# A change to a kernel

A Trainium2 kernel in Tile. Each change is traced through the code before it is run; then its result is given, and at the end why.

## The inputs

From the reference program:

~~~python
D_MODEL = 1024
BATCH = 1
SEQ = 1024
DEPTH = 1
GRID_W = 64
CTX_LEN = 256
N_MIXERS = 3
NORM_EPS = 1e-6
MOD_CHUNKS = 6
SHORT_CONV_WIDTH = 4
SHORT_CONV_PAD = (2, 1)
LRU_WIDTH = 1280
LRU_BLOCKS = 10
LRU_BLOCK = LRU_WIDTH // LRU_BLOCKS
RG_C = 8.0
HGRN_HEAD_DIM = 128
HGRN_HEADS = D_MODEL // HGRN_HEAD_DIM
HGRN_CHUNK = 32
SSD_INNER = 2 * D_MODEL
SSD_HEAD_DIM = 64
SSD_HEADS = SSD_INNER // SSD_HEAD_DIM
SSD_GROUPS = 8
SSD_HPG = SSD_HEADS // SSD_GROUPS
SSD_STATE = 128
SSD_BC = SSD_GROUPS * SSD_STATE
SSD_CONV_DIM = SSD_INNER + 2 * SSD_BC
SSD_CHUNK = 64
FFN_HIDDEN = 2816
FFN_CONV = 3
kernel_name = 'hybrid_rglru_hgrn2_ssd_convffn_dit'
~~~

The reference program's inputs, by name, type and shape:

~~~text
x: float32 [1, 1024, 1024]
c: float32 [1, 1024]
ctx: float32 [1, 256, 1024]
c_ctx: float32 [1024]
mod_w: float32 [1, 1024, 6144]
mod_b: float32 [1, 6144]
ffn_w_up: float32 [1, 1024, 5632]
ffn_conv_w: float32 [1, 3, 3, 5632]
ffn_conv_b: float32 [1, 5632]
ffn_w_down: float32 [1, 2816, 1024]
lru_w_in: float32 [1, 1024, 2560]
lru_conv_w: float32 [1, 4, 1280]
lru_conv_b: float32 [1, 1280]
lru_gate_w: float32 [1, 2, 2, 10, 128, 128]
lru_gate_b: float32 [1, 2, 2, 10, 128]
lru_lambda: float32 [1, 2, 1280]
lru_w_out: float32 [1, 1280, 1024]
hgrn_lb_logits: float32 [1, 2, 1024]
hgrn_w_in: float32 [0, 1024, 5120]
hgrn_norm_w: float32 [0, 128]
hgrn_w_out: float32 [0, 1024, 1024]
ssd_w_in: float32 [0, 1024, 6208]
ssd_conv_w: float32 [0, 4, 4096]
ssd_conv_b: float32 [0, 4096]
ssd_dt_bias: float32 [0, 2, 32]
ssd_a_log: float32 [0, 2, 32]
ssd_d: float32 [0, 32]
ssd_norm_w: float32 [0, 2048]
ssd_w_out: float32 [0, 2048, 1024]
final_norm_w: float32 [1024]
~~~

## The kernel

This version passes the check below.

~~~python
import itertools
from contextlib import ExitStack
import numpy as np
import concourse.bacc as bacc
import concourse.bass as bass
import concourse.tile as tile
from concourse import mybir
from concourse.masks import make_identity
from concourse._compat import with_exitstack
F32 = mybir.dt.float32
F32R = mybir.dt.float32r
AF = mybir.ActivationFunctionType
ALU = mybir.AluOpType
ENG = mybir.EngineType
PSUM = bass.MemoryType.PSUM
NOSYNC = mybir.DependencyInfo(mybir.DependencyClass.NoSync, mybir.DependencyReason.DATA)
P = 128
D = 1024
KD = D // P
CTX = 256
LAT = 1024
NTOK = CTX + LAT
LRU = 1280
NCH = LRU // P
FH = 2816
NF = FH // P
EPS = 1e-6
GW = 64
ROWS = LAT // GW
CHUNKS = ((0, 512), (512, 512), (1024, 256))
ON_PE = {(k, 0) for k in range(8)} | {(0, 1), (1, 1), (2, 1), (7, 1)}
PE_GAPS = {(3, 1): ((0, 0),), (4, 0): ((0, 1),), (4, 1): ((1, 0),)}
PE_NEXT = ((1, 1), (2, 0), (2, 1))
PE_STEPS = ((3, 0), (4, 0), (5, 0), (6, 0), (7, 0), (7, 1))
HF_DVE = {5, 6, 7}
REP = 16
XSPLIT = ((0, 512), (512, 1024), (1024, NTOK))
XLO_POOL = set()
HS_POOL = 0
MRAW = 5
GROUPS = tuple((j, j + 1) for j in range(0, NF, 2))
DOWN_LAST = {40: 3, 41: 1, 42: 2, 43: 3}
ON_ACT = {(9, 0), (9, 1)}
GL_POOL = set(range(2, 20))
C_CW = 0
C_CB = C_CW + 4 * NCH
C_GB = C_CB + NCH
C_LAM = C_GB + 4 * NCH
C_FW = C_LAM + 2 * NCH
C_FB = C_FW + 9 * 2 * NF
C_MB = C_FB + 2 * NF
C_C = C_MB + 6 * KD
NPAR = C_C + 2 * KD
@with_exitstack
def tile_kernel(ctx: ExitStack, tc: tile.TileContext, x, cx, par, mod_b, mod1, mod2, wyx, gw, w_out, w_up, w_down, fw, out):
    nc = tc.nc
    V, S, G, T = nc.vector, nc.scalar, nc.gpsimd, nc.tensor
    act = S.activation
    load = nc.sync.dma_start
    last = [None]
    def ordered(ins):
        if last[0] is not None:
            tc.add_manual_dep(ins.ins, last[0], NOSYNC, reason="table sets")
        last[0] = ins.ins.name
        return ins
    def pool(name, bufs=1, side=None, **kw):
        return tc.alloc_tile_pool(name=name, bufs=bufs, side=side, reuse_waits="tile", **kw)
    def lo_part(eng, lo, src, hi):
        eng.tensor_tensor(lo, src, hi.bitcast(F32), op=ALU.subtract)
    def mm(o, w, r, start, stop):
        T.matmul(o, w, r, start=start, stop=stop)
    const = ctx.enter_context(tc.tile_pool(name="const", bufs=1))
    ident = const.tile([P, P], F32, name="ident")
    make_identity(nc, ident)
    ones = const.tile([P, P], F32, name="ones")
    V.memset(ones, 1.0)
    ones_r = const.tile([P, P], F32R, name="ones_r")
    V.tensor_copy(ones_r, ones)
    pr = const.tile([P, NPAR], F32, name="pr")
    load(pr, par)
    silu_c = const.tile([P, KD, 2], F32, name="silu_c")
    V.tensor_scalar(pr[:, C_MB + KD:C_MB + 2 * KD], pr[:, C_MB + KD:C_MB + 2 * KD], 1.0, None, op0=ALU.add)
    md1 = const.tile([P, KD, 2, 2], F32, name="md1")
    eps = const.tile([P, 1], F32, name="eps")
    V.memset(eps, EPS)
    meps = const.tile([P, 1], F32, name="meps")
    V.memset(meps, -0.5 * EPS)
    stat = const.tile([P, 4, 26], F32, name="stat")
    def rstd_est(ss, nv, rs, src, junk):
        if src is not None:
            act(junk, src, AF.Square, accum_out=ss, scale=D ** -0.5)
        ordered(act(rs, ss, AF.Abs_reciprocal_sqrt, bias=eps))
        act(nv, ss, AF.Identity, bias=meps, scale=-0.5)
    def rstd_step(nv, rs, t):
        V.scalar_tensor_tensor(t, rs, rs, nv, op0=ALU.mult, op1=ALU.mult)
        V.scalar_tensor_tensor(rs, t, 1.5, rs, op0=ALU.add, op1=ALU.mult)
    dr = ctx.enter_context(tc.tile_pool(name="dr", bufs=1, space=bass.MemoryType.DRAM))
    gp = pool("gp", side="right")
    g1 = gp.tile([P, D], F32, name="g1")
    g2 = gp.tile([P, D], F32, name="g2")
    rp = pool("rp", side="right")
    sh2 = rp.tile([P, D], F32, name="sh2")
    sc2 = rp.tile([P, D], F32, name="sc2")
    hp = pool("h", side="right")
    hh, hl = {}, {}
    def h_tile(d, k, name):
        d[k] = hp.tile([P, NTOK], F32R, tag=f"{name}{k}", name=f"{name}{k}")
    def h_place(name):
        return hp.tile([P, NTOK], F32, tag=name, name="ld")[:, :D]
    wp = pool("w")
    ps_x = pool("ps_x", side="right", space=PSUM)
    ps_b = pool("ps_b", bufs=5, space=PSUM)
    def bank():
        return ps_b.tile([P, 512], F32, tag="pb", name="pb")
    def split(raw, lo_eng):
        wh = wp.tile([P, KD, P], F32R, tag="wh", name="wh", bufs=3)
        wl = wp.tile([P, KD, P], F32R, tag="wl", name="wl", bufs=3)
        S.copy(wh, raw)
        lo_part(lo_eng, wl, raw, wh)
        return wh, wl
    def load_weight(n):
        raw = wp.tile([P, KD, P], F32, tag="raw", name="raw", bufs=2)
        load(raw, wyx[n].rearrange("p (k m) -> p k m", k=KD))
        return raw
    def weight(n, lo_eng):
        return split(load_weight(n), lo_eng)
    def k_high(outs, spans, w, k):
        for i, ws in enumerate(w):
            for o, (a, n) in zip(outs, spans):
                mm(o, ws[:, k], hh[k][:, a:a + n], k == 0 and i == 0, False)
    def k_low(outs, spans, w, k):
        for o, (a, n) in zip(outs, spans):
            mm(o, w[0][:, k], hl[k][:, a:a + n], False, k == KD - 1)
    def k_step(outs, spans, w, k):
        wh, wl = w
        for o, (a, n) in zip(outs, spans):
            mm(o, wh[:, k], hh[k][:, a:a + n], k == 0, False)
            mm(o, wh[:, k], hl[k][:, a:a + n], False, False)
        for o, (a, n) in zip(outs, spans):
            mm(o, wl[:, k], hh[k][:, a:a + n], False, k == KD - 1)
    YS = ((CTX, 512), (CTX + 512, 512))
    def x_outs():
        xp = ps_x.tile([P, 1536], F32, tag="xp", name="xp")
        return xp, [xp[:, a:a + n] for a, n in CHUNKS]
    p0 = pool("p0")
    xT = p0.tile([P, KD, NTOK], F32, name="xT")
    def head_load(place, src):
        t = p0.tile([P, D], F32, tag="ld", name="ld", bufs=8) if place is None else h_place(place)
        load(t, src)
        return t
    def x_load(i):
        return head_load({8: "hh7", 9: "hh6"}.get(i), cx[i * P:(i + 1) * P] if i < 2 else x[(i - 2) * P:(i - 1) * P])
    def mod_load(k, s):
        mr[k, s] = head_load(None if s else f"hl{k}", mod1[k, :, s * D:(s + 1) * D])
    def mod_b1(k, s):
        return pr[:, C_MB + s * KD + k:C_MB + s * KD + k + 1]
    def mod_pe(k, s):
        i = 2 * k + s
        pm = pm_all[:, 2 * REP * i:2 * REP * (i + 1)]
        for kk in range(KD):
            mm(pm.rearrange("p (r v) -> p r v", v=2), mr[k, s][:, kk * P:(kk + 1) * P], silu_c[:, kk].unsqueeze(1).to_broadcast([P, REP, 2]), kk == 0, kk == KD - 1)
        pms[k, s] = pm
    def mod_dve(k, s):
        for v, row in enumerate((sh2, sc2)):
            V.scalar_tensor_tensor(junk, mr[k, s], 1.0, row, op0=ALU.mult, op1=ALU.mult, accum_out=md1[:, k, s, v:v + 1])
        V.tensor_scalar(md1[:, k, s], md1[:, k, s], mod_b1(k, s), None, op0=ALU.add)
    def modulate(k):
        for s in range(2):
            if (k, s) in ON_PE:
                act(md1[:, k, s], pms.pop((k, s))[:, :2], AF.Identity, bias=mod_b1(k, s))
        hf = xT[:, k]
        for v, t in ((1, slice(0, CTX)), (0, slice(CTX, NTOK))):
            shift, scale = (md1[:, k, s, v:v + 1] for s in range(2))
            if k in HF_DVE:
                V.tensor_scalar(hf[:, t], hf[:, t], scale, shift, op0=ALU.mult, op1=ALU.add)
            else:
                act(hf[:, t], hf[:, t], AF.Identity, bias=shift, scale=scale)
        if k:
            h_tile(hh, k, "hh")
        last[0] = S.copy(hh[k], hf).ins.name
    def low(k):
        h_tile(hl, k, "hl")
        lo_part(V, hl[k], xT[:, k], hh[k])
    def evac(p):
        for j, pts in zip((2 * p, 2 * p + 1), tps.pop(p)):
            for q, pt in enumerate(pts):
                o, pv = xT[:, 4 * q:4 * q + 4, j * P:(j + 1) * P], pt.rearrange("p (a b) -> p a b", a=4)
                (V.tensor_copy if j % 2 or q else S.copy)(o, pv)
                yield
    mr, pms, tps = {}, {}, {}
    with tc.manual_schedule(engines={ENG.PE, ENG.DVE, ENG.Activation}):
        act(silu_c, pr[:, C_C:].rearrange("p (t k) -> p k t", t=2), AF.Silu)
        act(stat[:, 0, :1], eps, AF.Abs_reciprocal_sqrt)
        xts = [x_load(j) for j in range(NTOK // P)]
        w_x = load_weight(NCH)
        mod_load(0, 0)
        h_tile(hh, 0, "hh")
        bp, _ = x_outs()
        bcs = [bp[:, :512], bp[:, 512:1024], bp[:, 1024:], bank()]
        for i, pb in enumerate(bcs):
            v, q = divmod(i, 2)
            for k in range(4):
                dg = xT[:, i, k * P:(k + 1) * P]
                V.tensor_scalar(dg, ident, silu_c[:, 4 * q + k, v:v + 1], None, op0=ALU.mult)
                mm(pb[:, k * P:(k + 1) * P], ones, dg, True, True)
        pm_all = bank()
        for p in range(5):
            ev = evac(p - 1) if p else iter(())
            ss, nv, rs, tm = (stat[:, j, 2 * p:2 * p + 2] for j in range(4))
            for j in range(2):
                act(hh[0][:, :D], xts[2 * p + j], AF.Square, accum_out=ss[:, j:j + 1], scale=D ** -0.5)
            ordered(act(rs, ss, AF.Abs_reciprocal_sqrt, bias=eps))
            next(ev, None)
            V.tensor_scalar(nv, ss, -0.5, -0.5 * EPS, op0=ALU.mult, op1=ALU.add)
            V.tensor_tensor(tm, rs, rs, op=ALU.mult)
            V.tensor_tensor(tm, tm, nv, op=ALU.mult)
            V.scalar_tensor_tensor(rs, tm, 1.5, rs, op0=ALU.add, op1=ALU.mult)
            tps[p] = []
            for a in range(2):
                j = 2 * p + a
                for block in PE_GAPS.get((p, a), ()):
                    mod_pe(*block)
                xt = xts[j]
                if a:
                    G.tensor_tensor(xt, xt, rs[:, a:a + 1].to_broadcast([P, D]), op=ALU.mult)
                else:
                    V.tensor_scalar(xt, xt, rs[:, a:a + 1], None, op0=ALU.mult)
                pts = [bank(), bank()]
                for k in range(KD):
                    T.transpose(pts[k // 4][:, k % 4 * P:(k % 4 + 1) * P], xt[:, k * P:(k + 1) * P], ident)
                tps[p].append(pts)
                if j < KD:
                    mod_load(j, 1)
                if j + 1 < KD:
                    mod_load(j + 1, 0)
                next(ev, None)
            for _ in ev:
                pass
            if p == 1:
                for i, pb in enumerate(bcs):
                    (S.copy if i < 2 else V.tensor_copy)((sh2, sc2)[i // 2][:, i % 2 * 512:i % 2 * 512 + 512], pb)
        w_y = load_weight(0)
        junk = h_place("hh7")
        w_x = split(w_x, V)
        for _ in evac(4):
            pass
        for block in PE_NEXT:
            mod_pe(*block)
        blocks = iter(PE_STEPS)
        sums = iter([(k, s) for k in range(KD) for s in range(2) if (k, s) not in ON_PE])
        def mod_next():
            block = next(sums, None)
            if block:
                mod_dve(*block)
        mod_next()
        modulate(0)
        low(0)
        xp, xo0 = x_outs()
        y0 = [bank(), bank()]
        ks = iter(range(KD))
        def y_step(n):
            for k in itertools.islice(ks, n):
                k_step(y0[:1], YS[:1], w_y, k)
        for k in range(KD):
            if k + 1 < KD:
                modulate(k + 1)
            mod_next()
            if k == 4:
                w_y = split(w_y, V)
            if k + 1 < KD:
                low(k + 1)
            k_high(xo0, CHUNKS, w_x, k)
            block = next(blocks, None)
            if block:
                mod_pe(*block)
            else:
                y_step(2)
            k_low(xo0, CHUNKS, w_x, k)
        y_step(KD)
        for k in range(KD):
            k_step(y0[1:], YS[1:], w_y, k)
    p0.release()
    gwp = pool("gwp")
    wk = pool("wk")
    mp = pool("mp")
    def mod_steps():
        for n, c in mods:
            acc = mp.tile([P, 512], F32, tag="macc", name="macc")
            G.memset(acc, 0.0)
            cols = n * D + c
            load(acc[0:1], mod_b[:, cols + 2 * D:cols + 2 * D + 512])
            yield
            for kk in range(KD):
                r = mp.tile([P, 512], F32, tag="mraw", name="mraw", bufs=MRAW)
                load(r, mod2[kk * P:(kk + 1) * P, cols:cols + 512])
                V.scalar_tensor_tensor(acc, r, silu_c[:, kk, 0:1], acc, op0=ALU.mult, op1=ALU.add)
                if kk == KD - 1:
                    full.append((n, c, acc))
                yield
    def mod_hi():
        if not full:
            return None
        n, c, acc = full.pop(0)
        ah = mp.tile([P, 512], F32R, tag="mraw", name="mah", bufs=MRAW)
        al = mp.tile([P, 512], F32R, tag="mraw", name="mal", bufs=MRAW)
        S.copy(ah, acc)
        return n, c, acc, ah, al
    def mod_lo(m):
        if m:
            n, c, acc, ah, al = m
            lo_part(V, al, acc, ah)
    def mod_sum(m):
        if not m:
            return None
        n, c, acc, ah, al = m
        pb = bank()
        mm(pb, ones_r, ah, True, False)
        mm(pb, ones_r, al, False, True)
        return n, c, pb
    def mod_done(m):
        if not m:
            return
        n, c, pb = m
        dst = (g1, sh2, sc2, g2)[n]
        V.tensor_scalar(dst[:, c:c + 512], pb, float(n == 2), None, op0=ALU.add)
    full = []
    mods = [(n, c) for n in range(4) for c in (0, 512)]
    rgd = dr.tile([NCH - 2, P, LAT], F32, name="rgd")
    rgd2 = [dr.tile([P, LAT], F32, name=f"rgd{t}") for t in (NCH - 2, NCH - 1)]
    def gate_weight(t):
        raw = wp.tile([P, 4, P], F32, tag="raw", name="raw", bufs=2)
        load(raw, gw[t].rearrange("p (k m) -> p k m", k=4))
        wh = gwp.tile([P, 4, P], F32R, tag="gh", name="gwh")
        wl = gwp.tile([P, 4, P], F32R, tag="gl", name="gwl")
        S.copy(wh, raw)
        lo_part(G, wl, raw, wh)
        return wh, wl
    def y_done(yb):
        gy = wk.tile([P, LAT], F32, tag="gy", name="gy", bufs=2)
        for q in range(2):
            ordered(act(gy[:, q * 512:(q + 1) * 512], yb[q], AF.Gelu_apprx_tanh))
        return gy
    def y_half(yb, q, w):
        for k in range(KD):
            k_step(yb[q:q + 1], YS[q:q + 1], w, k)
    def conv_centre(t, xp):
        xc = wk.tile([P, NTOK], F32, tag="xc", name="xc")
        act(xc, xp[:, :NTOK], AF.Identity, bias=pr[:, C_CB + t:C_CB + t + 1], scale=pr[:, C_CW + t * 4 + 2:C_CW + t * 4 + 3])
        return xc
    def conv_taps(t, xp, xc):
        for tap in (0, 1, 3):
            s = tap - 2
            for a, b in ((0, CTX), (CTX, NTOK)):
                oa, ob = max(a, a - s), min(b, b - s)
                V.scalar_tensor_tensor(xc[:, oa:ob], xp[:, oa + s:ob + s], pr[:, C_CW + t * 4 + tap:C_CW + t * 4 + tap + 1], xc[:, oa:ob], op0=ALU.mult, op1=ALU.add)
    def conv_split(xc):
        xh = wk.tile([P, NTOK], F32R, tag="xh", name="xh")
        xl = wk.tile([P, NTOK], F32R, tag="xl", name="xl")
        for i, (a, b) in enumerate(XSPLIT):
            S.copy(xh[:, a:b], xc[:, a:b])
            lo_part(G if i in XLO_POOL else V, xl[:, a:b], xc[:, a:b], xh[:, a:b])
        return xc, xh, xl
    def gate_mm(xs, w, d, g):
        _, xh, xl = xs
        wh, wl = w
        j = 2 * d + g
        bs = [bank() for _ in CHUNKS]
        for b, (a, n) in zip(bs, CHUNKS):
            mm(b[:, :n], wh[:, j], xh[:, a:a + n], True, False)
            mm(b[:, :n], wh[:, j], xl[:, a:a + n], False, False)
            mm(b[:, :n], wl[:, j], xh[:, a:a + n], False, True)
        return bs
    def gate_sig(t, d, g, bs):
        j = 2 * d + g
        gb = pr[:, C_GB + j * NCH + t:C_GB + j * NCH + t + 1]
        dst = wk.tile([P, NTOK], F32, tag="rb"[g], name="rb"[g], bufs=(3, 2)[g])
        for b, (a, n) in zip(bs, CHUNKS):
            o = dst[:, a:a + n] if g == 0 else b[:, :n]
            ordered(act(o, b[:, :n], AF.Sigmoid, bias=gb))
        return dst
    def gate_mul(dst, bs, xc):
        for b, (a, n) in zip(bs, CHUNKS):
            V.tensor_tensor(dst[:, a:a + n], b[:, :n], xc[:, a:a + n], op=ALU.mult)
    def decay_a(t, d, r, a):
        c = d * NCH + t
        ordered(act(a, r, AF.Exp, scale=sp[:, 4, c:c + 1]))
    def decay_b(t, d, r):
        c = d * NCH + t
        ordered(act(r, r, AF.Tanh, scale=sp[:, 5, c:c + 1]))
    def decay(t, d, r):
        a = wk.tile([P, NTOK], F32, tag="a", name="a", bufs=2)
        decay_a(t, d, r, a)
        decay_b(t, d, r)
        return a
    def recur(d, a, r, b):
        recur_in(a, r, b)
        recur_scan(d, a, b)
    def recur_in(a, r, b):
        V.scalar_tensor_tensor(r, a, 1.0, r, op0=ALU.add, op1=ALU.mult)
        V.tensor_tensor(b, b, r, op=ALU.mult)
    def recur_scan(d, a, b):
        if d == 0:
            V.tensor_tensor_scan(a, a, b, 0.0, op0=ALU.mult, op1=ALU.add)
        else:
            V.tensor_tensor_scan(a[:, CTX - 1::-1], a[:, CTX - 1::-1], b[:, CTX - 1::-1], 0.0, op0=ALU.mult, op1=ALU.add)
            V.tensor_tensor_scan(a[:, NTOK - 1:CTX - 1:-1], a[:, NTOK - 1:CTX - 1:-1], b[:, NTOK - 1:CTX - 1:-1], a[:, 0:1], op0=ALU.mult, op1=ALU.add)
    def both(a_t, r):
        hs = r[:, :LAT]
        V.tensor_tensor(hs, a_t[0][:, CTX:], a_t[1][:, CTX:], op=ALU.add)
        return hs
    def gated(t, hs, gy):
        (G if t < HS_POOL else V).tensor_tensor(hs, hs, gy, op=ALU.mult)
        load(rgd[t] if t < NCH - 2 else rgd2[t - NCH + 2], hs)
    wpairs, wraw = {}, {}
    op = None
    def wo_load(c, m):
        wraw[c, m] = wp.tile([P, 2, 512], F32, tag="raw", name="wor", bufs=2)
        load(wraw[c, m], w_out[2 * m * P:(2 * m + 2) * P, c * 512:(c + 1) * 512].rearrange("(k p) n -> p k n", p=P))
    def wo_split(pl, c, m, lo):
        raw = wraw.pop((c, m))
        wh = pl.tile([P, 2, 512], F32R, tag="wh", name="woh", bufs={id(wp): 3, id(op): 2}[id(pl)])
        wl = pl.tile([P, 2, 512], F32R, tag="wl", name="wol", bufs={id(wp): 3, id(op): 2}[id(pl)])
        S.copy(wh, raw)
        lo_part(lo, wl, raw, wh)
        wpairs[c, m] = wh, wl
    def wo_pair(pl, c, m, lo=G):
        wo_load(c, m)
        wo_split(pl, c, m, lo)
    def rg_load(pl, i, bufs):
        m = NCH if pl is op else NCH - 2
        gh, gl = (pl.tile([P, m, P], F32R, tag=n, name=n, bufs=bufs)[:, :NCH - 2] for n in ("rgh", "rgl"))
        raw = (opa if i == 0 else op if i % 2 else op0).tile([P, NCH - 2, P], F32, tag="rgr", name="rgr")
        load(raw, rgd[:, :, i * P:(i + 1) * P].rearrange("t p n -> p t n"))
        return gh, gl, raw
    def rg_all(i):
        gh = op.tile([P, NCH, P], F32R, tag="rgh", name="rgh", bufs=2)
        gl = op.tile([P, NCH, P], F32R, tag="rgl", name="rgl", bufs=2)
        raw = op.tile([P, NCH - 2, P], F32, tag="rgr", name="rgr")
        r2 = op.tile([P, 2, P], F32, tag="rg2", name="rg2", bufs=2)
        cols = slice(i * P, (i + 1) * P)
        load(raw, rgd[:, :, cols].rearrange("t p n -> p t n"))
        for j in range(2):
            load(r2[:, j], rgd2[j][:, cols])
        rgs[i] = gh, gl, raw, r2
    def rg_split(i):
        gh, gl, raw, r2 = rgs[i]
        S.copy(gh[:, :NCH - 2], raw)
        S.copy(gh[:, NCH - 2:], r2)
        lo_part(V, gl[:, :NCH - 2], raw, gh[:, :NCH - 2])
        lo_part(V, gl[:, NCH - 2:], r2, gh[:, NCH - 2:])
    def out_mm(pb, c, i, ks):
        for k in ks:
            wh, wl = wpairs[c, k // 2]
            if c == 0 and k >= NCH - 2:
                gh, gl = (r[:, i * P:(i + 1) * P] for r in last2[k])
            else:
                gh, gl = (r[:, k] for r in rgs[i][:2])
            mm(pb, gh, wh[:, k % 2], k == 0, False)
            mm(pb, gl, wh[:, k % 2], False, False)
            mm(pb, gh, wl[:, k % 2], False, k == NCH - 1)
    NL = 2 * NCH
    lam = pr[:, C_LAM:C_LAM + NL]
    sp = const.tile([P, 6, NL], F32, name="sp")
    def exp_lambda():
        ordered(act(sp[:, 0], lam, AF.Abs))
        ordered(act(sp[:, 0], sp[:, 0], AF.Exp, scale=-1.0))
    def softplus_lambda():
        V.tensor_scalar(sp[:, 1], sp[:, 0], 2.0, None, op0=ALU.add)
        V.reciprocal(sp[:, 1], sp[:, 1])
        V.tensor_tensor(sp[:, 1], sp[:, 1], sp[:, 0], op=ALU.mult)
        V.tensor_tensor(sp[:, 2], sp[:, 1], sp[:, 1], op=ALU.mult)
        V.memset(sp[:, 3], 1.0 / 19.0)
        for n in (17, 15, 13, 11, 9, 7, 5, 3, 1):
            V.tensor_tensor(sp[:, 3], sp[:, 3], sp[:, 2], op=ALU.mult)
            V.tensor_scalar(sp[:, 3], sp[:, 3], 1.0 / n, None, op0=ALU.add)
        V.scalar_tensor_tensor(sp[:, 3], sp[:, 3], 2.0, sp[:, 1], op0=ALU.mult, op1=ALU.mult)
        V.tensor_scalar(sp[:, 0], lam, -1.0, 0.0, op0=ALU.mult, op1=ALU.max)
        V.tensor_tensor(sp[:, 3], sp[:, 3], sp[:, 0], op=ALU.add)
        V.tensor_scalar(sp[:, 4], sp[:, 3], -8.0, None, op0=ALU.mult)
        V.tensor_scalar(sp[:, 5], sp[:, 3], 4.0, None, op0=ALU.mult)
    with tc.manual_schedule(engines={ENG.PE, ENG.DVE, ENG.Activation, ENG.Pool}):
        exp_lambda()
        xc = conv_centre(0, xp)
        wg = gate_weight(0)
        wx = weight(NCH + 1, G)
        conv_taps(0, xp, xc)
        gy = wk.tile([P, LAT], F32, tag="gy", name="gy", bufs=2)
        ordered(act(gy[:, :512], y0[0], AF.Gelu_apprx_tanh))
        xs = conv_split(xc)
        softplus_lambda()
        ordered(act(gy[:, 512:], y0[1], AF.Gelu_apprx_tanh))
        wy = weight(1, G)
        prev = None
        steps = mod_steps()
        def gate(d, g):
            bs = gate_mm(xs, wg, d, g)
            (r_t, b_t)[g][d] = dst = gate_sig(t, d, g, bs)
            return dst, bs
        def mod(n):
            for _ in range(n):
                next(steps, None)
        for t in range(NCH - 1):
            r_t, b_t = {}, {}
            xp, xo = x_outs()
            ks = iter(range(KD))
            def x_steps(n):
                for _ in range(n):
                    k_step(xo, CHUNKS, wx, next(ks))
            gate(0, 0)
            x_steps(1)
            if prev:
                recur_in(prev[1][0], prev[2][0], prev[3][0])
                recur_scan(0, prev[1][0], prev[3][0])
                mod(1)
            i0 = gate(0, 1)
            mh = mod_hi()
            if prev:
                recur_in(prev[1][1], prev[2][1], prev[3][1])
            gate_mul(*i0, xs[0])
            x_steps(2)
            gate(1, 0)
            if prev:
                recur_scan(1, prev[1][1], prev[3][1])
            mod_lo(mh)
            if prev:
                hs = both(prev[1], prev[2][1])
                gated(prev[0], hs, prev[4])
            x_steps(1)
            i1 = gate(1, 1)
            pm = mod_sum(mh)
            mod(3)
            wg = gate_weight(t + 1)
            wx_next = weight(NCH + t + 2, G) if t < NCH - 2 else wo_pair(wp, 0, 0)
            gate_mul(*i1, xs[0])
            mod_done(pm)
            if t == NCH - 2:
                assert not full and next(steps, 0) == 0
                mp.release()
                opa = pool("opa")
                rg0 = rg_load(opa, 0, 1)
            x_steps(4)
            a_t = {d: wk.tile([P, NTOK], F32, tag="a", name="a", bufs=2) for d in range(2)}
            decay_a(t, 0, r_t[0], a_t[0])
            decay_b(t, 0, r_t[0])
            decay_a(t, 1, r_t[1], a_t[1])
            mod(4)
            xc = conv_centre(t + 1, xp)
            decay_b(t, 1, r_t[1])
            if t == NCH - 2:
                S.copy(rg0[0], rg0[2])
                lo_part(G, rg0[1], rg0[2], rg0[0])
            wy_next = weight(t + 2, G) if t < NCH - 2 else wo_pair(wp, 0, 1)
            conv_taps(t + 1, xp, xc)
            yb = [bank(), bank()]
            for q in range(2):
                y_half(yb, q, wy)
            wx, wy = wx_next, wy_next
            ordered(act(r_t[0], r_t[0], AF.Sqrt))
            mod(1)
            xs = conv_split(xc)
            ordered(act(r_t[1], r_t[1], AF.Sqrt))
            prev = t, a_t, r_t, b_t, gy
            gy = y_done(yb)
        t = NCH - 1
        r_t, b_t = {}, {}
        gate(0, 0)
        recur(0, prev[1][0], prev[2][0], prev[3][0])
        i0 = gate(0, 1)
        gate_mul(*i0, xs[0])
        gate(1, 0)
        recur_in(prev[1][1], prev[2][1], prev[3][1])
        i1 = gate(1, 1)
        hp.release()
        ps_x.release()
        ps_f = pool("ps_f", bufs=3, side="right", space=PSUM)
        op = pool("op", side="right")
        op0 = pool("op0", side="right")
        wo_load(0, 2)
        wo_load(0, 3)
        rgs = {0: rg0, 1: rg_load(op0, 1, 3), 2: rg_load(op0, 2, 3)}
        wo_split(wp, 0, 2, V)
        wo_split(op, 0, 3, V)
        wo_load(0, 4)
        S.copy(rgs[1][0], rgs[1][2])
        S.copy(rgs[2][0], rgs[2][2])
        lo_part(V, rgs[1][1], rgs[1][2], rgs[1][0])
        rgs[3] = rg_load(op0, 3, 3)
        recur_scan(1, prev[1][1], prev[3][1])
        lo_part(V, rgs[2][1], rgs[2][2], rgs[2][0])
        rgs[4] = rg_load(op, 4, 2)
        wo_load(1, 0)
        a_t = [wk.tile([P, NTOK], F32, tag=tag, name="a") for tag in ("xh", "xl")]
        for d in range(2):
            decay_a(t, d, r_t[d], a_t[d])
            decay_b(t, d, r_t[d])
        hs8 = both(prev[1], prev[2][1])
        gated(prev[0], hs8, prev[4])
        pbs = {}
        def first(i):
            pbs[i] = ps_f.tile([P, 512], F32, tag="pb", name="pb") if i in (2, 3, 4) else bank()
            out_mm(pbs[i], 0, i, range(NCH - 2))
        first(0)
        first(1)
        for d in range(2):
            ordered(act(r_t[d], r_t[d], AF.Sqrt))
        gate_mul(*i1, xs[0])
        first(2)
        V.tensor_copy(rgs[3][0], rgs[3][2])
        lo_part(V, rgs[3][1], rgs[3][2], rgs[3][0])
        rgs[5] = rg_load(op, 5, 2)
        last2 = {NCH - 2: [op0.tile([P, LAT], F32R, name=f"r8{n}") for n in "hl"]}
        recur_in(a_t[0], r_t[0], b_t[0])
        recur_scan(0, a_t[0], b_t[0])
        first(3)
        S.copy(rgs[4][0], rgs[4][2])
        S.copy(last2[NCH - 2][0], hs8)
        lo_part(V, rgs[4][1], rgs[4][2], rgs[4][0])
        rgs[6] = rg_load(op0, 6, 3)
        first(4)
        S.copy(rgs[5][0], rgs[5][2])
        lo_part(V, rgs[5][1], rgs[5][2], rgs[5][0])
        rgs[7] = rg_load(op0, 7, 3)
        recur_in(a_t[1], r_t[1], b_t[1])
        lo_part(V, last2[NCH - 2][1], hs8, last2[NCH - 2][0])
        wo_split(op, 0, 4, V)
        wo_load(1, 1)
        first(5)
        recur_scan(1, a_t[1], b_t[1])
        for i in range(6):
            out_mm(pbs[i], 0, i, (NCH - 2,))
        for i in (6, 7):
            S.copy(rgs[i][0], rgs[i][2])
        hs = both(a_t, r_t[1])
        gated(t, hs, gy)
        last2[NCH - 1] = [op0.tile([P, LAT], F32R, tag=n, name=f"r9{n}", bufs=3) for n in ("rgh", "rgl")]
        for q in range(2):
            cols = slice(q * 512, (q + 1) * 512)
            S.copy(last2[NCH - 1][0][:, cols], hs[:, cols])
            lo_part(V, last2[NCH - 1][1][:, cols], hs[:, cols], last2[NCH - 1][0][:, cols])
        for i in range(6):
            out_mm(pbs[i], 0, i, (NCH - 1,))
        for i in (6, 7):
            lo_part(V, rgs[i][1], rgs[i][2], rgs[i][0])
        opa.release()
        wk.release()
        gwp.release()
        x1p = pool("x1")
        x1 = [x1p.tile([P, D], F32, name=f"x1_{i}") for i in range(KD)]
        def x1_load(i):
            load(x1[i], x[i * P:(i + 1) * P])
        def to_gated(i):
            V.tensor_tensor(pbs[i], pbs[i], g1[:, cs], op=ALU.mult)
        def to_x1(i):
            V.tensor_tensor(x1[i][:, cs], pbs[i], x1[i][:, cs], op=ALU.add)
        cs = slice(0, 512)
        for i in range(4):
            x1_load(i)
        rg_all(0)
        for i in range(4, KD):
            x1_load(i)
        for i in range(3):
            to_gated(i)
        to_x1(0)
        to_gated(3)
        to_x1(1)
        for i in (6, 7):
            pbs[i] = bank()
        for m in range(5):
            for i in (6, 7):
                out_mm(pbs[i], 0, i, (2 * m, 2 * m + 1))
            wo_split(wp if m < 3 else op, 1, m, V)
            if m < 3:
                wo_load(1, m + 2)
            if m == 0:
                to_gated(4)
                to_x1(2)
                to_gated(5)
                to_x1(3)
            elif m == 1:
                rg_split(0)
                rg_all(1)
                to_x1(4)
                to_x1(5)
            elif m == 3:
                rg_split(1)
        for i in (6, 7):
            to_gated(i)
            to_x1(i)
        op0.release()
        op1 = pool("op1", side="right")
        tiles = [n for j in range(NF) for n in (j, NF + j)]
        wu = {}
        us = {}
        def up_load(n):
            raw = wp.tile([P, KD, P], F32, tag="raw", name="raw", bufs=2)
            load(raw, w_up[n].rearrange("p (k m) -> p k m", k=KD))
            return raw
        def weight_up(n):
            return split(up_load(n), G)
        def up_psum(pos):
            return (ps_u2 if pos % 3 == 2 else ps_u).tile([P, LAT], F32, tag="u", name="u")
        def up_k(pos, u, q, k):
            wh, wl = wu[tiles[pos]]
            o, s = u[:, q * 512:(q + 1) * 512], slice(q * 512, (q + 1) * 512)
            mm(o, wh[:, k], h2h[:, k, s], k == 0, False)
            mm(o, wh[:, k], h2l[:, k, s], False, False)
            mm(o, wl[:, k], h2h[:, k, s], False, k == KD - 1)
        raw = up_load(tiles[0])
        wu[tiles[0]] = [op1.tile([P, KD, P], F32R, tag=n, name=n) for n in ("wh", "wl")]
        S.copy(wu[tiles[0]][0], raw)
        lo_part(V, wu[tiles[0]][1], raw, wu[tiles[0]][0])
        raw = up_load(tiles[1])
        ps_f.release()
        ps_b.release()
        ps_d = pool("ps_d", bufs=2, space=PSUM)
        ps_u = pool("ps_u", bufs=2, space=PSUM)
        ps_t = pool("ps_t", bufs=2, side="right", space=PSUM)
        h2p = pool("h2")
        h2h = h2p.tile([P, KD, LAT], F32R, name="h2h")
        h2l = h2p.tile([P, KD, LAT], F32R, name="h2l")
        xns, pts = {}, {}
        def turn(i):
            pts[i] = [ps_t.tile([P, 512], F32, tag="pt", name="pt") for q in range(2)]
            for k in range(KD):
                T.transpose(pts[i][k // 4][:, k % 4 * P:(k % 4 + 1) * P], xns[i][:, k * P:(k + 1) * P], ident)
        def h2_part(i, hi):
            for q, pt in enumerate(pts[i]):
                pv = pt.rearrange("p (k n) -> p k n", k=4)
                oh, ol = (t[:, 4 * q:4 * q + 4, i * P:(i + 1) * P] for t in (h2h, h2l))
                if hi:
                    S.copy(oh, pv)
                else:
                    lo_part(V, ol, pv, oh)
        cs = slice(512, D)
        for i in range(KD):
            if i + 2 < KD:
                rg_all(i + 2)
            pbs[i] = ps_d.tile([P, 512], F32, tag="pd", name="pd")
            out_mm(pbs[i], 1, i, range(2))
            if i > 1:
                turn(i - 2)
                h2_part(i - 2, True)
            out_mm(pbs[i], 1, i, range(2, NCH))
            if i > 1:
                h2_part(i - 2, False)
            to_gated(i)
            to_x1(i)
            if i + 2 < KD:
                rg_split(i + 2)
            if i == KD - 1:
                wu[tiles[1]] = split(raw, V)
            xns[i] = op1.tile([P, D], F32, tag="xn", name="xn", bufs=2)
            ss, nv, rs, tm = (stat[:, j, 10 + i:11 + i] for j in range(4))
            rstd_est(ss, nv, rs, x1[i], xns[i])
            rstd_step(nv, rs, tm)
            V.scalar_tensor_tensor(xns[i], x1[i], rs, sc2, op0=ALU.mult, op1=ALU.mult)
            V.tensor_tensor(xns[i], xns[i], sh2, op=ALU.add)
        for p in range(2):
            us[p] = up_psum(p)
        for k in range(3):
            up_k(0, us[0], 0, k)
        turn(KD - 2)
        h2_part(KD - 2, True)
        h2_part(KD - 2, False)
        for k in range(3, KD):
            up_k(0, us[0], 0, k)
        for k in range(KD // 2):
            up_k(1, us[1], 0, k)
        turn(KD - 1)
        h2_part(KD - 1, True)
        h2_part(KD - 1, False)
        for k in range(KD // 2, KD):
            up_k(1, us[1], 0, k)
        for p in range(2):
            for k in range(KD):
                up_k(p, us[p], 1, k)
    op1.release()
    op.release()
    rp.release()
    ps_t.release()
    ps_u2 = pool("ps_u2", side="right", space=PSUM)
    fp = pool("fp", side="right")
    TAPS = [(dy, dx) for dy in (-1, 0, 1) for dx in (-1, 0, 1) if (dy, dx) != (0, 0)]
    def conv2d(pos):
        n = tiles[pos]
        u = us.pop(pos)
        acc = fp.tile([P, LAT], F32, tag="acc", name="acc", bufs=3)
        def w(dy, dx):
            c = C_FW + (3 * (dy + 1) + dx + 1) * 2 * NF + n
            return pr[:, c:c + 1]
        act(acc, u, AF.Identity, bias=pr[:, C_FB + n:C_FB + n + 1], scale=w(0, 0))
        uv = u.rearrange("p (a b) -> p a b", b=GW)
        av = acc.rearrange("p (a b) -> p a b", b=GW)
        for dy, dx in TAPS:
            r0, r1 = max(0, -dy), ROWS - max(0, dy)
            c0, c1 = max(0, -dx), GW - max(0, dx)
            o = av[:, r0:r1, c0:c1]
            V.scalar_tensor_tensor(o, uv[:, r0 + dy:r1 + dy, c0 + dx:c1 + dx], w(dy, dx), o, op0=ALU.mult, op1=ALU.add)
        return acc
    gs, ws = {}, {}
    def down_weight(j, c):
        pl, n, tags = (fp, 512, ("dr", "dh", "dl")) if c is not None else (wp, D, ("raw", "wh", "wl"))
        cs = slice(c * 512, (c + 1) * 512) if c is not None else slice(0, D)
        raw, wh, wl = (pl.tile([P, n], dt, tag=tag, name=tag, bufs=nb)
                       for tag, dt, nb in zip(tags, (F32, F32R, F32R), (2, 4, 4) if c is not None else (2, 3, 3)))
        load(raw, w_down[j * P:(j + 1) * P, cs])
        G.tensor_tensor(raw, raw, g2[:, cs], op=ALU.mult)
        S.copy(wh, raw)
        lo_part(G, wl, raw, wh)
        for q in range(2) if c is None else (c,):
            o = q * 512 if c is None else 0
            ws[j, q] = wh[:, o:o + 512], wl[:, o:o + 512]
    def down(group, i, c, idle_act=False, bank=ps_d):
        pd = bank.tile([P, 512], F32, tag="pd", name="pd")
        ts = slice(i * P, (i + 1) * P)
        for m, j in enumerate(group):
            (wh, wl), (gh, gl) = ws[j, c], gs[j]
            mm(pd, gh[:, ts], wh, m == 0, False)
            mm(pd, gl[:, ts], wh, False, False)
            mm(pd, gh[:, ts], wl, False, m == len(group) - 1)
        xs = x1[i][:, c * 512:(c + 1) * 512]
        if idle_act:
            t = fp.tile([P, 512], F32, tag="dr", name="dt", bufs=2)
            S.copy(t, pd)
            G.tensor_tensor(xs, t, xs, op=ALU.add)
        else:
            V.tensor_tensor(xs, pd, xs, op=ALU.add)
    def prepare(g, c):
        return lambda: [down_weight(j, c) for j in GROUPS[g]]
    NG = len(GROUPS)
    todo = [(0, prepare(0, 0)), (0, prepare(0, 1))]
    for g in range(NG - 1):
        for c in range(2):
            todo += [(1, lambda g=g, i=i, c=c: down(GROUPS[g], i, c, (g, c) in ON_ACT)) for i in range(KD)]
            if g + 1 < NG - 1:
                todo.append((0, prepare(g + 1, c)))
    todo.reverse()
    def down_step(n):
        while n and todo:
            is_product, f = todo.pop()
            f()
            n -= is_product
    for pos in range(len(tiles)):
        n_down = 0 if pos < 5 else DOWN_LAST.get(pos, 4)
        if pos == 4:
            down_step(0)
        if pos > 1:
            us[pos] = up_psum(pos)
            for q in range(2):
                for k in range(KD):
                    up_k(pos, us[pos], q, k)
                    if k % 4 == 3 and n_down:
                        down_step(1)
                        n_down -= 1
        wu.pop(tiles[pos])
        if pos + 2 < len(tiles):
            wu[tiles[pos + 2]] = weight_up(tiles[pos + 2])
        else:
            down_weight(GROUPS[-1][pos + 2 - len(tiles)], None)
        acc = conv2d(pos)
        if pos % 2 == 0:
            aa = acc
        else:
            ordered(act(aa, aa, AF.Silu))
            V.tensor_tensor(aa, aa, acc, op=ALU.mult)
            gh = fp.tile([P, LAT], F32R, tag="gh", name="gh", bufs=4)
            gl = fp.tile([P, LAT], F32R, tag="gl", name="gl", bufs=4)
            S.copy(gh, aa)
            lo_part(G if pos // 2 in GL_POOL else V, gl, aa, gh)
            gs[pos // 2] = gh, gl
    down_step(len(todo))
    fwb = g1
    load(fwb, fw.to_broadcast([P, D]))
    for pl in (ps_u2, ps_u, ps_d):
        pl.release()
    ps_d = pool("ps_e", bufs=8, space=PSUM)
    ordered(act(stat[:, 2, 25:26], eps, AF.Abs_reciprocal_sqrt))
    def rows_sum(i):
        o = fp.tile([P, D], F32, tag="acc", name="o", bufs=3)
        ss, nv, rs = (stat[:, j, 18 + i:19 + i] for j in range(3))
        for c in range(2):
            cs = slice(c * 512, (c + 1) * 512)
            down(GROUPS[-1], i, c, bank=ps_d)
            if i == KD - 1:
                act(o[:, cs], x1[i][:, cs], AF.Square, accum_out=(rs, ss)[c], scale=D ** -0.5)
        if i:
            rows_out(i - 1, os.pop(i - 1))
        if i == KD - 1:
            V.tensor_tensor(ss, ss, rs, op=ALU.add)
            V.tensor_tensor(o[:, :512], x1[i][:, :512], fwb[:, :512], op=ALU.mult)
        rstd_est(ss, nv, rs, x1[i] if i < KD - 1 else None, o)
        os[i] = o
    def rows_out(i, o):
        nv, rs, t = (stat[:, j, 18 + i:19 + i] for j in range(1, 4))
        rstd_step(nv, rs, t)
        rows = out[i * P:(i + 1) * P]
        if i < KD - 1:
            V.scalar_tensor_tensor(o, x1[i], rs, fwb, op0=ALU.mult, op1=ALU.mult)
            load(rows, o)
        else:
            S.mul(o[:, :512], o[:, :512], rs)
            S.dma_start(rows[:, :512], o[:, :512])
            V.scalar_tensor_tensor(o[:, 512:], x1[i][:, 512:], rs, fwb[:, 512:], op0=ALU.mult, op1=ALU.mult)
            load(rows[:, 512:], o[:, 512:])
    with tc.manual_schedule(engines={ENG.PE, ENG.DVE, ENG.Activation}):
        os = {}
        for i in range(KD):
            rows_sum(i)
        rows_out(KD - 1, os.pop(KD - 1))
    ps_d.release()
    for pl in (fp, gp, h2p, x1p, wp):
        pl.release()
def kernel(*, x, c, ctx, c_ctx, mod_w, mod_b, ffn_w_up, ffn_conv_w, ffn_conv_b, ffn_w_down, lru_w_in, lru_conv_w,
           lru_conv_b, lru_gate_w, lru_gate_b, lru_lambda, lru_w_out, final_norm_w, **unused):
    def cols(a):
        return np.asarray(a).reshape(-1, P).T
    def tiles(w):
        n = w.shape[1] // P
        return np.ascontiguousarray(w.reshape(KD, P, n, P).transpose(2, 1, 0, 3).reshape(n, P, KD * P))
    from concourse.bass_utils import run_bass_kernel_spmd
    arr = np.asarray
    mod_w = arr(mod_w)[0]
    par = np.concatenate([
        cols(arr(lru_conv_w)[0].reshape(4, NCH, P).transpose(1, 0, 2)),
        cols(lru_conv_b), cols(lru_gate_b), cols(lru_lambda), cols(ffn_conv_w), cols(ffn_conv_b), cols(mod_b),
        cols(c), cols(c_ctx)], axis=1)
    assert par.shape == (P, NPAR)
    mod1 = np.empty((KD, P, 2, D), np.float32)
    for k in range(KD):
        for s in range(2):
            w = mod_w[:, s * D + k * P:s * D + (k + 1) * P]
            mod1[k, :, s] = w.reshape(KD, P, P).transpose(1, 0, 2).reshape(P, D) if (k, s) in ON_PE else w.T
    gate = arr(lru_gate_w)[0].reshape(4, NCH, P, P).transpose(1, 2, 0, 3).reshape(NCH, P, 4 * P)
    ins = {
        "x": arr(x)[0], "cx": arr(ctx)[0], "par": par, "mod_b": arr(mod_b),
        "mod1": mod1.reshape(KD, P, 2 * D), "mod2": mod_w[:, 2 * D:],
        "wyx": tiles(arr(lru_w_in)[0]), "gw": gate, "w_out": arr(lru_w_out)[0], "w_up": tiles(arr(ffn_w_up)[0]),
        "w_down": arr(ffn_w_down)[0], "fw": arr(final_norm_w).reshape(1, D),
    }
    ins = {k: np.ascontiguousarray(v) for k, v in ins.items()}
    nc = bacc.Bacc("TRN2", target_bir_lowering=False, num_devices=1)
    aps = {k: nc.dram_tensor(f"{k}_dram", v.shape, mybir.dt.from_np(v.dtype), kind="ExternalInput").ap() for k, v in ins.items()}
    out = nc.dram_tensor("out_0_dram", (LAT, D), F32, kind="ExternalOutput").ap()
    with tile.TileContext(nc) as tc:
        tile_kernel(tc, *[aps[k] for k in ins], out)
    nc.finalize()
    r = run_bass_kernel_spmd(nc, [{f"{k}_dram": v for k, v in ins.items()}], core_ids=[0])
    return r.results[0]["out_0_dram"].reshape(1, LAT, D)
~~~

## The check

Each version is built for the chip and then run in the instruction-level simulator with its race detector on. The run must end, and the outputs must be finite and agree with the reference within bounds. A version can fail by a data race, a semaphore race, a deadlock, NaN or inf, wrong values, a read of memory that it has not written, or a refusal by the build. The simulator fills memory that was never written with NaN and refuses most reads of bytes that still belong to an earlier tile. Tile gives a tile its slot at its first write; tiles of one tag take their slots in the order in which the code first writes them, while other ready work may be reordered; a deadlock over slots is found when the kernel is built.

## Change 1, to the kernel above

~~~diff
--- before.py
+++ after.py
@@ -30,10 +30,10 @@
 CHUNKS = ((0, 512), (512, 512), (1024, 256))
 ON_PE = {(k, 0) for k in range(8)} | {(0, 1), (1, 1), (2, 1), (7, 1)}
 PE_GAPS = {(3, 1): ((0, 0),), (4, 0): ((0, 1),), (4, 1): ((1, 0),)}
-PE_NEXT = ((1, 1), (2, 0), (2, 1))
-PE_STEPS = ((3, 0), (4, 0), (5, 0), (6, 0), (7, 0), (7, 1))
+PE_NEXT = ((1, 1), (2, 0))
+PE_STEPS = ((2, 1), (3, 0), (4, 0), (5, 0), (6, 0), (7, 0), (7, 1))
 HF_DVE = {5, 6, 7}
-REP = 16
+REP = 32
 XSPLIT = ((0, 512), (512, 1024), (1024, NTOK))
 XLO_POOL = set()
 HS_POOL = 0
@@ -155,19 +155,20 @@
     def mod_b1(k, s):
         return pr[:, C_MB + s * KD + k:C_MB + s * KD + k + 1]
     def mod_pe(k, s):
-        i = 2 * k + s
-        pm = pm_all[:, 2 * REP * i:2 * REP * (i + 1)]
+        if k not in pms:
+            pms[k] = bank().rearrange("p (s r v) -> p s r v", s=8, v=2)
         for kk in range(KD):
-            mm(pm.rearrange("p (r v) -> p r v", v=2), mr[k, s][:, kk * P:(kk + 1) * P], silu_c[:, kk].unsqueeze(1).to_broadcast([P, REP, 2]), kk == 0, kk == KD - 1)
-        pms[k, s] = pm
+            mm(pms[k][:, s], mr[k, s][:, kk * P:(kk + 1) * P], silu_c[:, kk].unsqueeze(1).to_broadcast([P, REP, 2]), kk == 0, kk == KD - 1)
+    def mod_take(k):
+        pm = pms.pop(k)
+        for s in range(2):
+            if (k, s) in ON_PE:
+                act(md1[:, k, s], pm[:, s, 0], AF.Identity, bias=mod_b1(k, s))
     def mod_dve(k, s):
         for v, row in enumerate((sh2, sc2)):
             V.scalar_tensor_tensor(junk, mr[k, s], 1.0, row, op0=ALU.mult, op1=ALU.mult, accum_out=md1[:, k, s, v:v + 1])
         V.tensor_scalar(md1[:, k, s], md1[:, k, s], mod_b1(k, s), None, op0=ALU.add)
     def modulate(k):
-        for s in range(2):
-            if (k, s) in ON_PE:
-                act(md1[:, k, s], pms.pop((k, s))[:, :2], AF.Identity, bias=mod_b1(k, s))
         hf = xT[:, k]
         for v, t in ((1, slice(0, CTX)), (0, slice(CTX, NTOK))):
             shift, scale = (md1[:, k, s, v:v + 1] for s in range(2))
@@ -203,7 +204,6 @@
                 dg = xT[:, i, k * P:(k + 1) * P]
                 V.tensor_scalar(dg, ident, silu_c[:, 4 * q + k, v:v + 1], None, op0=ALU.mult)
                 mm(pb[:, k * P:(k + 1) * P], ones, dg, True, True)
-        pm_all = bank()
         for p in range(5):
             ev = evac(p - 1) if p else iter(())
             ss, nv, rs, tm = (stat[:, j, 2 * p:2 * p + 2] for j in range(4))
@@ -220,6 +220,8 @@
                 j = 2 * p + a
                 for block in PE_GAPS.get((p, a), ()):
                     mod_pe(*block)
+                    if block == (0, 1):
+                        mod_take(0)
                 xt = xts[j]
                 if a:
                     G.tensor_tensor(xt, xt, rs[:, a:a + 1].to_broadcast([P, D]), op=ALU.mult)
@@ -237,15 +239,19 @@
             for _ in ev:
                 pass
             if p == 1:
-                for i, pb in enumerate(bcs):
-                    (S.copy if i < 2 else V.tensor_copy)((sh2, sc2)[i // 2][:, i % 2 * 512:i % 2 * 512 + 512], pb)
+                for i in (3, 2):
+                    V.tensor_copy((sh2, sc2)[i // 2][:, i % 2 * 512:i % 2 * 512 + 512], bcs[i])
         w_y = load_weight(0)
         junk = h_place("hh7")
+        for i in (0, 1):
+            S.copy(sh2[:, i * 512:i * 512 + 512], bcs[i])
         w_x = split(w_x, V)
         for _ in evac(4):
             pass
         for block in PE_NEXT:
             mod_pe(*block)
+            if block == (1, 1):
+                mod_take(1)
         blocks = iter(PE_STEPS)
         sums = iter([(k, s) for k in range(KD) for s in range(2) if (k, s) not in ON_PE])
         def mod_next():
@@ -254,7 +260,6 @@
                 mod_dve(*block)
         mod_next()
         modulate(0)
-        low(0)
         xp, xo0 = x_outs()
         y0 = [bank(), bank()]
         ks = iter(range(KD))
@@ -264,17 +269,18 @@
         for k in range(KD):
             if k + 1 < KD:
                 modulate(k + 1)
+            low(k)
+            if k == 3:
+                w_y = split(w_y, V)
             mod_next()
-            if k == 4:
-                w_y = split(w_y, V)
-            if k + 1 < KD:
-                low(k + 1)
             k_high(xo0, CHUNKS, w_x, k)
             block = next(blocks, None)
             if block:
                 mod_pe(*block)
-            else:
-                y_step(2)
+                if block[0] < 7 or block[1]:
+                    mod_take(block[0])
+            if k > 4:
+                y_step(1 + (k == 7))
             k_low(xo0, CHUNKS, w_x, k)
         y_step(KD)
         for k in range(KD):
@@ -712,7 +718,7 @@
         raw = up_load(tiles[1])
         ps_f.release()
         ps_b.release()
-        ps_d = pool("ps_d", bufs=2, space=PSUM)
+        ps_d = pool("ps_d", bufs=2, side="right", space=PSUM)
         ps_u = pool("ps_u", bufs=2, space=PSUM)
         ps_t = pool("ps_t", bufs=2, side="right", space=PSUM)
         h2p = pool("h2")
~~~

### Trace

1. Hunks, in diff order.
 - `PE_NEXT` loses (2,1), `PE_STEPS` gains it at the front (seven entries), and `REP` goes from 16 to 32.
 - `mod_pe` takes one `bank()` per k (tag "pb", 5 slots), viewed as [P,8,32,2]. New `mod_take(k)` writes `md1[:, k, s]`. `modulate` loses its `md1` writes.
 - `pm_all` is removed.
 - `mod_take(0)` is added at gap (0,1).
 - After p == 1 only `bcs[3]` and `bcs[2]` are copied. `bcs[0]` and `bcs[1]` are copied after `junk`.
 - `mod_take(1)` is added after (1,1).
 - `low(0)` is removed before the loop. In the loop, `low(k)` replaces `low(k+1)`, `w_y` is split at k == 3, `mod_take` follows `mod_pe`, and `y_step` runs for k > 4.
 - `ps_d` moves to the right side of PSUM.

2. Shapes of the new bank. 8·32·2 = 512 fp32, exactly one 2 KiB bank. `pms[k][:, s]` is [P,32,2], and the moving operand is broadcast to [P, REP, 2] = [P,32,2], so they match. `pm[:, s, 0]` is [P,2], the shape of `md1[:, k, s]`. ScalarE may read PSUM.

3. Does the start flag of (k,1) destroy the result of (k,0) in the same bank? The Trainium skill's PSUM page says that a first matmul clears written bits over the bank and leaves data in place. Group (k,0) ends at kk = 7 before (k,1) begins: (0,0) at p3/a1 and (0,1) at p4/a0. The later group has `start` only at kk == 0 and uses columns 64 to 127. Nothing further accumulates on columns 0 to 63, so the values survive.

4. Can the five "pb" slots form a cycle? Slots go out at first write.
 - `bcs[3]` plus four `pts` of p = 0 use 5. At p = 1 the transposes wait for `evac(0)` copies, which depend on older matmuls and transposes.
 - At p = 3, a = 1, `pms[0]` takes one slot, and with the four `pts` of p3 this makes 5. These wait for `evac(2)`, which ACT and DVE carry in that same trip without needing a later PE result.
 - At p = 4, a = 0, `mod_pe(0,1)` needs no new slot, and `mod_take(0)` releases the bank before `pms[1]` at a = 1.
 - `pms[2]` opens in `PE_NEXT` and is taken in trip 0; `pms[3]` to `pms[6]` each open and close in one trip. At trip 5, `pms[7]` and `y0[0]` are live, leaving three slots. No cycle appears.

5. Late copies of `bcs[0]` and `bcs[1]`. Both lie in the first `xp` tile, the only slot of `ps_x`. The next `xp` is first written by `k_high(xo0, ..., 0)`, and the ACT copies into `sh2` stand before it, waiting only for old matmuls. `mod_dve`, the first reader of `sh2`, comes at `mod_next()` after them. The row mapping is the same: i = 0,1 go to `sh2` and i = 2,3 to `sc2`. Closed.

6. Slots of the h pool. `mr[k,0]` sits in the slot of `hl{k}`, so `low(k)` must follow its last reader. (1,0) is at p4 and `low(1)` is in trip 1. (2,0) is in `PE_NEXT` and `low(2)` is in trip 2. (3,0), (4,0), (5,0), (6,0) are in trips 1, 2, 3, 4, before `low(3)` to `low(6)`. (7,0) is in trip 5 and `low(7)` in trip 7. `junk` lies in "hh7", last used in trip 2; `hh[7]` is first written in trip 6. No cycle.

7. Who writes `md1[:, k]` before `modulate(k)` reads it? `modulate` now contains no write, so the order rests on `mod_take`. `modulate(0)` follows `mod_take(0)` at p4, and `mod_take(1)` stands before the loop. In trip k the order is `modulate(k + 1)`, `low(k)`, `mod_next()`, `k_high`, `mod_pe(*block)`, then `mod_take(block[0])` under `if block[0] < 7 or block[1]`.
 - Trip 0: `modulate(1)`; block (2,1), take 2.
 - Trip 1: `modulate(2)`; block (3,0), take 3.
 - Trip 2: `modulate(3)`; block (4,0), take 4.
 - Trip 3: `modulate(4)`; block (5,0), take 5.
 - Trip 4: `modulate(5)`; block (6,0), take 6.
 - Trip 5: `modulate(6)`; block (7,0): 7 < 7 is false and s is 0, so no take.
 - Trip 6: `modulate(7)` comes first; block (7,1) and take 7 come afterwards.
 Trips 0 to 5 hold. Trip 6 does not: `modulate(7)` reads `md1[:, 7, s, v:v+1]` before any instruction has written it.

8. Could another line have filled it? `md1` is a const tile with no memset. `mod_dve` writes only the blocks outside `ON_PE`, which are (3,1), (4,1), (5,1), (6,1). Both (7,0) and (7,1) are in `ON_PE`. Could dependency tracking hold the read back for the later `mod_take(7)`? Tracking follows program order, so the later ACT write waits for the read as write-after-read. In the earlier code the writes stood inside `modulate` itself, and (7,1) fell in trip 5, so this order was safe there.

9. Effect. 7 is in `HF_DVE`, so `V.tensor_scalar(hf[:, t], hf[:, t], scale, shift, ...)` takes its scale and shift from bytes of a const tile that no earlier tile occupied. The simulator holds NaN there. `xT[:, 7]` becomes NaN, then `hh[7]`, `hl[7]`, and every product with k = 7 into `xo0` and `y0`. The read belongs to the live tile, so it is not the refused stale-tile case. It appears as NaN at the DVE instruction or just after.

10. Remaining hunks. `w_y` split in trip 3 precedes `y_step` in trip 5. The y counts are 1, 1, 2, then the rest, and each k has `hh` and `hl` ready. The right-side `ps_d` takes 2 banks, `ps_t` 2, `ps_u` 4: 8 in total. `ps_t` is on top of `ps_d` when released, and `ps_u2` takes its place and is released before `ps_d`. The stack order holds.

11. Weighing. No build refusal, slot cycle or bank conflict was found ahead of trip 6. The read of `md1[:, 7]` before its write is certain on every schedule, because both orders are fixed by the code. Its cause is an unwritten read, and its visible form under a NaN fill is NaN on the way. The forecast is NaN, with the unwritten-read class as the near alternative name for the same fault.

Verdict before the run: it produces NaN or inf (chance of passing: 2 in 100).

### Result

The version read memory that it had not written, or went out of bounds.

~~~text
RuntimeError: Attempt to read data for sbuf tensor md1_71 (id: 11) accessed memory that's uninitialized
~~~

## Trying a fix

Step 7 found it: `md1_71` in the message is the const tile `md1`, read by `modulate(7)` in trip 6 before `mod_take(7)`. The repair must finish block (7,1) in trip 5; pairing it there with (7,0) leaves `PE_NEXT` and `PE_STEPS` as changed.

~~~diff
--- before.py
+++ after.py
@@ -278,6 +278,7 @@
             if block:
                 mod_pe(*block)
-                if block[0] < 7 or block[1]:
-                    mod_take(block[0])
+                if block == (7, 0):
+                    mod_pe(*next(blocks))
+                mod_take(block[0])
             if k > 4:
                 y_step(1 + (k == 7))
~~~

Trip 5 now runs (7,0), (7,1) and `mod_take(7)`, all before `modulate(7)` in trip 6, where the iterator is empty. `pms[7]` still takes one slot ahead of `y0[0]`, so the "pb" count stays within five. `mr[7, 0]` is read before `low(7)` in trip 7. The remaining risk is a later fault hidden by the first stop, perhaps in the moved `ps_d`; its 2 + 2 + 4 banks fit. A pass is likely. Chance of passing: 89 in 100.

The patched version passed the check.

The pass confirms that nothing reads `md1[:, 7]` unwritten once both k = 7 blocks and the take stand in trip 5; the patched version was not run on a chip. The patch cures the fault and gives up only the separate trip for (7,1). "The repair must finish block (7,1) in trip 5" is too strict: any place for it and `mod_take(7)` before trip 6's `modulate(7)` puts the write ahead of the read, such as the head of trip 6 itself. That placement was not run.

## Why change 1 failed

The rule comes from the message: the simulator stops a DVE read of SBUF bytes never written. Tile's dependencies follow program order, so a later write cannot feed an earlier read. Before the change, `modulate` wrote each `md1` block from the PE itself, just ahead of its own reads.

A chip would meet the same fault (inferred, not run): shift and scale for k = 7 would be whatever those SBUF bytes held.

The trace in hindsight. The cause was right, but the forecast kind was not: NaN was forecast and the simulator stopped at the unwritten read. Step 7 decided it.

Step 9 is false in "`xT[:, 7]` becomes NaN" and in "It appears as NaN at the DVE instruction or just after": the run stopped at the read, so no NaN was carried into `xT[:, 7]` or beyond. Step 11 repeats it in "its visible form under a NaN fill is NaN on the way"; the visible form was the refused read.

The patched version keeps the shared bank per k, the late `sh2` copies, the y counts and the right-side `ps_d`, so its pass in the simulator bears out steps 3, 5 and 10 there, and step 4 up to trip 5, where the patch changes when `pms[7]` is released.

To carry over. When writes are moved out of a consumer into a separate call in a pipelined loop, list the trip of each write and each read for every index, the last included, especially where a condition skips the call. For bytes that nothing has ever written, even inside a tile whose other bytes are written, as in `md1`, expect this simulator to stop at a DVE read of them instead of letting NaN flow on.
